# A change to a kernel

A Trainium2 kernel in Tile for eight cores. Each change is traced through the code before it is run; then its result is given, and at the end why.

## The inputs

From the reference program:

~~~python
D_MODEL = 1024
BATCH = 1
SEQ = 512
DEPTH = 2
HEAD_DIM = 64
GRID_W = 64
Q_BLOCK = 128
EPS = 1e-6
NEG_BIG = -1e30
F_MIN = 1e-6
A_HEADS = 6
A_KV_HEADS = 2
ROPE_THETA = 10000.0
B_HEADS = 4
B_KEY_DIM = 64
B_CHUNK = 64
C_HEADS = 6
C_KV_HEADS = 2
C_BRANCHES = ((128, 1), (512, 4), (2048, 16))
D_FF = 2816
CONV_W = 3
A_W = A_HEADS * HEAD_DIM
B_W = B_HEADS * HEAD_DIM
B_K = B_HEADS * B_KEY_DIM
C_W = C_HEADS * HEAD_DIM
MIX_W = A_W + B_W + C_W
SPLITS = (A_W, A_KV_HEADS * HEAD_DIM, A_KV_HEADS * HEAD_DIM,
          B_K, B_K, B_K, B_W, B_W,
          C_W, C_KV_HEADS * HEAD_DIM, C_KV_HEADS * HEAD_DIM)
IN_W = sum(SPLITS)
kernel_name = "hybrid_parallel_rope_hgrn2_dilated_encoder"
_drawn_inputs = setup_float32
def setup_float32(seed: int = 0) -> dict:
    key = jax.random.key(0)
    ks = jax.random.split(key, 20)
    nrm = lambda k, shape, s: jax.random.normal(k, shape, jnp.float32) * s
    return {
        "x": nrm(ks[0], (BATCH, SEQ, D_MODEL), 1.0),
        "c": nrm(ks[1], (BATCH, D_MODEL), 1.0),
        "w_ada": nrm(ks[2], (DEPTH, D_MODEL, 6 * D_MODEL), D_MODEL ** -0.5),
        "b_ada": nrm(ks[3], (DEPTH, 6 * D_MODEL), 0.01),
        "norm_g": 1.0 + nrm(ks[4], (DEPTH, 2, D_MODEL), 0.01),
        "w_in": nrm(ks[5], (DEPTH, D_MODEL, IN_W), D_MODEL ** -0.5),
        "a_q_norm": 1.0 + nrm(ks[6], (DEPTH, HEAD_DIM), 0.01),
        "a_k_norm": 1.0 + nrm(ks[7], (DEPTH, HEAD_DIM), 0.01),
        "b_lb": nrm(ks[8], (2, DEPTH, B_K), 0.5),
        "b_out_norm": 1.0 + nrm(ks[9], (DEPTH, HEAD_DIM), 0.01),
        "c_q_norm": 1.0 + nrm(ks[10], (DEPTH, HEAD_DIM), 0.01),
        "c_k_norm": 1.0 + nrm(ks[11], (DEPTH, HEAD_DIM), 0.01),
        "w_out": nrm(ks[12], (DEPTH, MIX_W, D_MODEL), MIX_W ** -0.5),
        "w_up": nrm(ks[13], (DEPTH, D_MODEL, 2 * D_FF), D_MODEL ** -0.5),
        "conv_w": nrm(ks[14], (DEPTH, CONV_W, 2 * D_FF), CONV_W ** -0.5),
        "conv_b": nrm(ks[15], (DEPTH, 2 * D_FF), 0.01),
        "w_down": nrm(ks[16], (DEPTH, D_FF, D_MODEL), D_FF ** -0.5),
    }
def setup_float32(seed=0):
    import zlib
    import numpy as np
    out = dict(_drawn_inputs(seed))
    spreads = {}
    factors = {'norm_g': 4.774,
     'a_q_norm': 8.0,
     'a_k_norm': 8.0,
     'b_out_norm': 8.0,
     'c_q_norm': 8.0,
     'c_k_norm': 8.0,
     'conv_b': 7.222}
    for name, (base, spread) in spreads.items():
        noise = np.random.default_rng([zlib.crc32(name.encode()), seed]).standard_normal(out[name].shape)
        drawn = base * np.exp(spread * noise) if base else spread * noise
        out[name] = __import__('jax').numpy.asarray(drawn.astype(out[name].dtype))
    for name, factor in factors.items():
        out[name] = (out[name] * factor).astype(out[name].dtype)
    return out
def setup_inputs():
    return {k: jnp.asarray(v).astype(jnp.bfloat16) for k, v in setup_float32(0).items()}
~~~

## The kernel

This version passes the check below. Parts that the changes do not touch are left out, as marked.

~~~python
import numpy as np
import concourse.bass as bass
from concourse import mybir
A = mybir.AluOpType
AF = mybir.ActivationFunctionType
AX = mybir.AxisListType
BF = mybir.dt.bfloat16
F32 = mybir.dt.float32
F16 = mybir.dt.float16
U8 = mybir.dt.uint8
ALL = [list(range(8))]
EPS = 1e-6
NEG = -1e30
FLOOR = float(np.log(1e-6) - np.log1p(-1e-6))
STRIP = 640
NSC = 9
def input_shard_spec():
    return {
        "w_ada": (None, None, ("core_a", "core_b", "hbm")),
        "b_ada": (None, ("core_a", "core_b", "hbm")),
    }
def _core_tables():
    inv = 10000.0 ** (-np.arange(0, 32, 2, dtype=np.float64) / 32)
    t = np.arange(512)
    def tab(ts):
        ar = (ts // 64)[:, None] * inv
        ac = (ts % 64)[:, None] * inv
        c = np.concatenate([np.cos(ar), np.cos(ar), np.cos(ac), np.cos(ac)], 1)
        s = np.concatenate([-np.sin(ar), np.sin(ar), -np.sin(ac), np.sin(ac)], 1)
        return c, s
# ... lines 31 to 57 left out
def _masks():
# ... lines 59 to 72 left out
    return out.reshape(2, 128, 256), side.reshape(2, 128, 768)
class _Tile:
    def __init__(self, make, prev, name):
        self.make, self.prev, self.name, self.t, self.acc = make, prev, name, None, []
    def __getitem__(self, k):
        if self.t is None:
            self.t = self.make()
        return self.t[k]
class _Op:
    __slots__ = ("engs", "cost", "fn", "deps", "succ", "dma", "cp", "left", "ready", "end", "inst", "n", "lat", "prio")
class _Plan:
    def __init__(self):
        self.ops, self.tags = [], {}
    def tile(self, pool, shape, dt, name, tag=None, n=1, **kw):
        tag = tag or name
        hist = self.tags.setdefault(tag, [])
        k = len(hist)
        prev = hist[k - n] if k >= n else None
        slot = f"{tag}_{k % n}"
        t = _Tile(lambda: pool.tile(shape, dt, name=f"{name}_{k}", tag=slot), prev, name)
        hist.append(t)
        return t
    def add(self, engs, cost, fn, r=(), w=(), after=(), dma=0.0, lat=0.0, prio=0.0):
        o = _Op()
        o.engs = engs if isinstance(engs, tuple) else (engs,)
        o.cost = cost if isinstance(cost, tuple) else (cost,) * len(o.engs)
        o.fn, o.dma, o.lat, o.n, o.succ, o.inst, o.prio = fn, dma, lat, len(self.ops), [], None, prio
        deps = set(a for a in after if a is not None)
        for keys, wr in ((r, False), (w, True)):
            for key in keys:
                t, sub = key if isinstance(key, tuple) else (key, None)
                for p, psub, pw in t.acc:
                    if (wr or pw) and (sub is None or psub is None or sub == psub):
                        deps.add(p)
                if t.prev is not None:
                    deps.update(p for p, _, _ in t.prev.acc)
        for keys, wr in ((r, False), (w, True)):
            for key in keys:
                t, sub = key if isinstance(key, tuple) else (key, None)
                t.acc.append((o, sub, wr))
        deps.discard(o)
        o.deps = list(deps)
        for d in deps:
            d.succ.append(o)
        self.ops.append(o)
        return o
    def run(self):
# ... lines 120 to 125 left out
        free = {}
        fifo = 0.0
        order = []
        while avail:
            best = None
            for o in avail:
                fin, st, e, c = min((max(free.get(e, 0.0), o.ready) + c, max(free.get(e, 0.0), o.ready), e, c)
                                    for e, c in zip(o.engs, o.cost))
                key = (st, -o.cp - o.prio, o.n)
                if best is None or key < best[0]:
                    best = (key, o, e, c, st)
            _, o, e, c, st = best
# ... lines 138 to 159 left out
        order.sort(key=lambda z: (z[0], z[1]))
# ... lines 161 to 165 left out
def kernel(tc, ins, outs):
# ... lines 167 to 179 left out
    V, S, G, T = nc.vector, nc.scalar, nc.gpsimd, nc.tensor
    ET = mybir.EngineType
    P = _Plan()
    DA = ("DVE", "ACT")
    with tc.sbuf_pool(name="sb", bufs=1) as sb, tc.psum_pool(name="ps", bufs=1) as pp, \
            tc.tile_pool(name="dr", bufs=1, space=bass.MemoryType.DRAM) as dp:
        def st(shape, dt, name, tag=None, n=1):
            return P.tile(sb, shape, dt, name, tag, n)
        def bank(tag, shape, dt=F32, n=1):
            full = [128, 512] if dt == F32 else [128, 1024]
            size = int(np.prod(shape[1:]))
            t = P.tile(pp, full, dt, "bank" + tag, "bank" + tag, n)
            pat = {1: None, 2: "p (a b) -> p a b", 3: "p (a b c) -> p a b c"}[len(shape) - 1]
            class _View:
                def __getitem__(self, k):
                    v = t[:, 0:size]
                    if pat:
                        v = v.rearrange(pat, **dict(zip("bc", shape[2:])))
                    return v[k]
            v = _View()
            v.key = t
            return v
        PSN = {"S": 2, "T": 2, "B": 2, "O": 1, "N": 1}
        def ps(tag, shape, dt=F32):
            return bank(tag + ("" if dt == F32 else ""), shape, dt, PSN[tag])
        def copy(e, o, i):
            return V.tensor_copy(o, i) if e == "DVE" else S.activation(o, i, AF.Copy)
        def mm8(outs_, lhs, rhs, n=8):
            for a in range(n):
                for o, l_, r_ in zip(outs_, lhs(a), rhs(a)):
                    T.matmul(o, lhsT=l_, rhs=r_, start=(a == 0), stop=(a == n - 1))
        def warm(n, after, rhs=None, key=None):
            pz = ps("S", [128, 512])
            def go(e):
                for _ in range(n):
                    i = T.matmul(pz[:], lhsT=idh[:], rhs=rhs() if rhs else side[:, 0:2, :].rearrange("p a b -> p (a b)"), start=True, stop=True)
                return i
            return P.add("PE", 0.23 * n, go, r=[idh, key or side], w=[pz.key], after=after)
        def load(dst, src, w, dma, r=(), after=(), eng="SP", dyn=False, gate=(), chain=False, prio=0.0):
            if chain:
                queued = dma
                for b_ in reversed(bulk):
                    if queued >= 2.5:
                        gate = tuple(gate) + (b_,)
                        break
                    queued += b_.dma
            def go(e):
                i = (nc.sync if e == "SP" else nc.scalar).dma_start(out=dst(), in_=src())
                for gt in gate:
                    if gt is not None:
                        tc.add_manual_dep(i.ins, gt.inst.ins.name,
                                          mybir.DependencyInfo(mybir.DependencyClass.Sync, mybir.DependencyReason.DATA),
                                          reason="load window")
                return i
            o = P.add(eng, 0.5 if dyn else 0.4, go, r=r, w=w, after=tuple(after) + tuple(gate) , dma=dma, prio=prio)
            if chain:
                bulk.append(o)
            return o
        def coll(sends, shared, r, w, dma, lat=0.0):
            def go(e):
                gr, sh = sends(), shared()
                with tc.collective(replica_groups=ALL, shared_outs=[t for ts in sh for t in ts], sems=len(gr)) as cc:
                    incs = []
                    for sem, bc in zip(cc.sems, gr):
                        inc = 0
                        for o, i, kw in bc:
                            inc += cc.remote_dma_broadcast_einops(o, i, remote_sem=sem, **kw)
                        incs.append(inc)
                    for sem, inc, ts in zip(cc.sems, incs, sh):
                        z = cc.wait_inc(sem, inc, acquire=ts)
                    return z
# ... lines 251 to 256 left out
        def load_ada(l, ks=range(4), gate=(), chain=False, ld=load, eng="SP"):
            if wada[l] is None:
                wada[l] = st([128, 8, 768], BF, f"wada{l}", "big")
            w = wada[l]
            for k in ks:
                ld(lambda k=k: w[:, 2 * k:2 * k + 2, :],
                   lambda k=k: ins["w_ada"][l].rearrange("(p a) n -> p a n", a=8)[:, 2 * k:2 * k + 2, :],
                   [(w, k)], 1.2, gate=gate, chain=chain, eng=eng)
# ... lines 265 to 290 left out
        WIN = [(512, 64, lambda: 640 + g * 64, 4), (448, 64, lambda: 896 + h * 256 + g * 64, 0),
# ... lines 292 to 294 left out
        def load_win(l, gates, chain=False, js=(1, 2, 3, 4, 5, 0, 6), load=load):
            if win[l] is None:
                win[l] = st([128, 8, 640], BF, f"win{l}", "win")
            w = win[l]
            wr = ins["w_in"][l].rearrange("(a p) n -> p a n", p=128)
            for j in js:
                o, n, src, key = WIN[j]
                load(lambda o=o, n=n: w[:, :, o:o + n], lambda n=n, src=src: wr[:, :, bass.ds(src(), n)],
                     [(w, (key, o))], 0.73 * n / 64, dyn=True, gate=gates, chain=chain)
        wkeys = lambda l, key: [(win[l], (k_, o)) for o, n, s_, k_ in WIN if k_ == key]
        eps = st([128, 4], F32, "eps")
        ones = st([128, 1], F32, "ones")
        o64 = st([128, 128], BF, "o64")
        idh = st([128, 128], F16, "idh")
        idb = st([128, 128], BF, "idb")
        Cc = st([128, 4, 64], F16, "Cc")
        def consts(e):
            V.memset(eps[:, 0:1], EPS)
            V.memset(eps[:, 2:3], -FLOOR)
            V.memset(eps[:, 3:4], 44.0)
            V.memset(eps[:, 1:2], EPS / 64.0)
# ... lines 316 to 321 left out
        ST = st([128, 2, 3, 64], F16, "ST")
        P.add("POOL", 0.35, lambda e: G.memset(ST[:], 0.0), w=[ST])
        P.add("DVE", 0.15, lambda e: V.tensor_copy(idh[:], idf()), r=[two], w=[idh])
        P.add("DVE", 0.15, lambda e: V.tensor_copy(idb[:], idf()), r=[two], w=[idb])
        X = st([128, 512], F32, "X")
        P.add("DVE", 0.3, lambda e: V.tensor_copy(X[:], xb[:]), r=[xb], w=[X])
        def rms_send(Gs, SH, gk, after=(), src=None):
            src = src or X
            xn = st([128, 512], F16, "xn")
            ss = st([128, 4], F32, "ss")
            sq_ = st([128, 256], F32, "rq", "sq")
            for c in range(2):
                cc = slice(256 * c, 256 * c + 256)
                P.add("ACT", 0.4, lambda e, c=c, cc=cc: S.activation(sq_[:], src[:, cc], AF.Square, accum_out=ss[:, 3 * c:3 * c + 1]),
                      r=[(src, c)], w=[sq_, (ss, 3 * c)], after=after)
            pm = ps("T", [128, 1])
            def pm_(e):
                for c in range(2):
                    i = T.matmul(pm[:], lhsT=c2(), rhs=ss[:, 3 * c:3 * c + 1], start=(c == 0), stop=(c == 1))
                return i
            pmo = P.add("PE", 0.4, pm_, r=[two, (ss, 0), (ss, 3)], w=[pm.key])
            P.add("ACT", 0.2, lambda e: S.activation(ss[:, 1:2], pm[:], AF.Ln, bias=eps[:, 0:1]), r=[pm.key, eps], w=[(ss, 1)])
            P.add("ACT", 0.2, lambda e: S.activation(ss[:, 2:3], ss[:, 1:2], AF.Exp, scale=-0.5), r=[(ss, 1)], w=[(ss, 2)])
# ... lines 345 to 347 left out
            for q in range(2):
                pt = ps("T", [128, 2, 128], F16)
                def tr(e, q=q, pt=pt):
                    for j in range(2):
                        T.transpose(pt[:, j, :], xn[:, 256 * q + 128 * j:256 * q + 128 * j + 128], idh[:])
                tro = P.add("PE", 0.25, tr, r=[(xn, q), idh], w=[pt.key])
                eng = ("DVE", "ACT")[q]
                for s in range(2):
# ... lines 356 to 362 left out
                            def ev(e, a=a, j=j, s=s, pt=pt):
                                o = hs[:, a].rearrange("p h f -> p (h f)")
                                i = pt[:, j, 64 * s:64 * s + 64]
                                if e == "DVE":
                                    return V.tensor_scalar(o, i, Gs(a), SH(a), op0=A.mult, op1=A.add)
                                return S.activation(o, i, AF.Identity, scale=Gs(a), bias=SH(a))
# ... lines 369 to 373 left out
        def gather(hs, name):
            hT = st([128, 8, 512], F16, name)
            def sends():
                hv = hT[:].rearrange("p a (h r f) -> p a h r f", h=2, r=8)
                return [[(hv[:, 4 * s:4 * s + 4, hh], hs[:, 4 * s:4 * s + 4, hh, :], dict(repeat="R p a f -> S p a R f"))
                         for hh in range(2)] for s in range(2)]
            o = coll(sends, lambda: [[hT[:, 4 * s:4 * s + 4, :]] for s in range(2)], [hs], [hT], 2.9)
            return hT, o
        def first_exchange(hs, m0, mg):
            hT = st([128, 8, 512], F16, "hTa")
            def sends():
                hv = hT[:].rearrange("p a (h r f) -> p a h r f", h=2, r=8)
                x = [[(hv[:, :, hh], hs[:, :, hh, :], dict(repeat="R p a f -> S p a R f"))] for hh in range(2)]
                return [x[0], ada_send(m0, mg), x[1]]
            coll(sends, lambda: [[hT[:, :, 0:256]], [mg[:]], [hT[:, :, 256:512]]], [hs, m0], [hT, mg], 3.0)
            return hT
# ... lines 390 to 404 left out
        def c_a(e):
            V.tensor_copy(cs[:], cT[:])
            return V.tensor_scalar(cw[:, :, 0], cs[:], -44.0, -1.0, op0=A.max, op1=A.mult)
        def c_b(e):
            S.activation(cw[:, :, 1], cw[:, :, 0], AF.Exp)
            S.activation(cw[:, :, 2], cw[:, :, 1], AF.Ln, bias=1.0)
            return S.activation(cw[:, :, 3], cw[:, :, 2], AF.Exp, scale=-1.0)
        def c_c(e):
            V.tensor_tensor(cs[:], cs[:], cw[:, :, 3], op=A.mult)
            V.tensor_copy(c16[:, :, 0], cs[:])
            return V.tensor_tensor(c16[:, :, 1], cs[:], c16[:, :, 0], op=A.subtract)
        P.add("DVE", 0.3, c_a, r=[cT], w=[cs, cw])
        P.add("ACT", 0.7, c_b, w=[cw])
        P.add("DVE", 0.5, c_c, r=[cw], w=[cs, c16])
        def ada(l, after=()):
            pa = ps("OT"[l], [128, 6, 2])
            for k in range(4):
                def mm(e, k=k):
                    for a in (2 * k, 2 * k + 1):
                        for j in range(6):
                            i = T.matmul(pa[:, j, :], lhsT=wada[l][:, a, 128 * j:128 * j + 128], rhs=c16[:, a, :],
                                         start=(a == 0 and j == 0), stop=(a == 7 and j == 5))
                    return i
# ... lines 428 to 431 left out
            def m_(e):
                V.tensor_tensor(m0[:, 0], pa[:, :, 0], vT[:, 32 + 6 * l:38 + 6 * l], op=A.add)
                return V.tensor_tensor(m0[:, 1], pa[:, :, 1], m0[:, 0], op=A.add)
            mo = P.add("DVE", 0.35, m_, r=[pa.key, (vT, 0)], w=[m0])
            return m0, mg, gs, mo
        def ada_send(m0, mg):
            return [(mg[:], m0[:, 1], dict(repeat="R p c -> S p R c"))]
        def ada_vec(l, m0, mg, gs, mo):
            m = lambda a, b: mg[:].rearrange("p r j -> p (r j)")[:, a:b]
            for i in range(2):
                P.add("DVE", 0.15, lambda e, i=i: V.scalar_tensor_tensor(
                    gs[:, i, :], m(8 + 24 * i, 16 + 24 * i), 1.0, vT[:, (2 * l + i) * 8:(2 * l + i) * 8 + 8],
                    op0=A.add, op1=A.mult), r=[mg, (vT, 0)], w=[(gs, i)])
            return m, gs, mg, mo
        def gate_rows(l, md):
# ... lines 447 to 449 left out
            dr = dp.tile([48, 128], F32, name=f"md{l}")
# ... lines 451 to 487 left out
        def lb_a(e):
            V.tensor_tensor(lbt[:, 2:3], vT[:, 44:45], vT[:, 45:46], op=A.subtract)
            return V.tensor_scalar(lbt[:, 2:3], lbt[:, 2:3], 80.0, None, op0=A.min)
        def lb_b(e):
            V.tensor_scalar(lbt[:, 3:4], lbt[:, 3:4], 1.0, None, op0=A.add)
            V.reciprocal(lbt[:, 0:1], lbt[:, 3:4])
            V.tensor_scalar(lbt[:, 1:2], lbt[:, 0:1], -1.0, 1.0, op0=A.mult, op1=A.add)
            return V.tensor_scalar(lbt[:, 2:3], lbt[:, 0:1], -1.0, 1e-6, op0=A.mult, op1=A.add)
        lbo = []
        def lower_bounds(after):
            P.add("DVE", 0.25, lb_a, r=[vT], w=[lbt], after=after)
            lbo.append(P.add("ACT", 0.2, lambda e: S.activation(lbt[:, 3:4], lbt[:, 2:3], AF.Exp), w=[lbt]))
            P.add("DVE", 0.4, lb_b, w=[lbt])
        gq = st([128, 2, 2, 64], F32, "gq")
        gt = st([128, 2, 2, 64], F32, "gt", "yd")
        def gq_(e):
            gv = gains[:].rearrange("p l (m k) d -> p l m k d", m=2)
            V.tensor_scalar(gt[:], gv[:, :, 0], sca(0), None, op0=A.mult)
            V.tensor_scalar(gq[:], gv[:, :, 1], sca(1), None, op0=A.mult)
            V.tensor_tensor(gq[:], gq[:], gt[:], op=A.add)
            return V.tensor_scalar(gq[:, :, 0, :], gq[:, :, 0, :], 0.125, None, op0=A.mult)
        P.add("DVE", 1.1, gq_, r=[gains, per], w=[gq, gt])
        CG, SG = [None, None], [None, None]
        def rope_gain(l, eng, after=()):
            E = {"DVE": V, "POOL": G}[eng]
# ... lines 513 to 516 left out
                def ropes(c):
                    if qk:
                        return rope()[:, c, 0:4, :]
                    return rope()[:, c, 4:6, :].unsqueeze(2).to_broadcast([128, 2, 3, 64])
                def cg(e, qk=qk, b0=b0, nb=nb):
                    if qk:
                        return E.tensor_tensor(CG[l][:, 0:4, :], rope()[:, 0, 0:4, :],
                                               gq[:, l, 1:2, :].to_broadcast([128, 4, 64]), op=A.mult)
                    for j in range(2):
                        i = E.tensor_tensor(CG[l][:, 4 + 3 * j:7 + 3 * j, :], rope()[:, 0, 4 + j:5 + j, :].to_broadcast([128, 3, 64]),
                                            gq[:, l, 0:1, :].to_broadcast([128, 3, 64]), op=A.mult)
                    return i
                P.add(eng, 0.5 if eng == "DVE" else 0.9, cg, r=[per, gq], w=[(CG[l], qk)], after=() if qk else after)
                w4 = lambda t: t.rearrange("p b (f x d) -> p b f x d", f=2, x=2)
                def sg(e, qk=qk):
                    for b in (range(4) if qk else (4, 7)):
                        n = 1 if qk else 3
                        rb = b if qk else 4 + (b - 4) // 3
                        for x in range(2):
                            o = SG[l][:, b, :].rearrange("p (f x d) -> p f x d", f=2, x=2)[:, :, x, :]
                            i = E.tensor_tensor(o, rope()[:, 1, rb, :].rearrange("p (f x d) -> p f x d", f=2, x=2)[:, :, x, :],
                                                gq[:, l, 1 - (1 if not qk else 0), :].rearrange("p (f x d) -> p f x d", f=2, x=2)[:, :, 1 - x, :],
                                                op=A.mult)
                        if n == 3:
                            i = E.tensor_copy(SG[l][:, b + 1:b + 3, :], SG[l][:, b:b + 1, :].to_broadcast([128, 2, 64]))
                    return i
                P.add(eng, 0.9 if eng == "DVE" else 2.0, sg, r=[per, gq], w=[(SG[l], qk)], after=() if qk else after)
        cvT = st([128, 3, 16], F32, "cvT")
        def conv_vectors():
            pc = ps("T", [128, 3, 16], BF)
            def pc_(e):
                for m in range(3):
                    i = T.transpose(pc[:, m, :], cvr[:, 128 * m:128 * m + 128], idb[0:16, 0:16])
                return i
            P.add("PE", 0.3, pc_, r=[cvr, idb], w=[pc.key])
            P.add("DVE", 0.2, lambda e: V.tensor_copy(cvT[:], pc[:]), r=[pc.key], w=[cvT])
        def load_wout(l, gates):
            wout[l] = t = st([128, 8, 1024], BF, f"wout{l}", "big")
            w = ins["w_out"][l]
            res = []
            for i, r0 in ((0, 0), (2, 640)):
                v = w[r0:r0 + 384, :].rearrange("(g q) n -> q g n", g=2)
                res.append(load(lambda i=i: t[:, i:i + 2, :], lambda v=v: v[0:128], [(t, i)], 1.6, gate=gates, chain=True))
                res.append(load(lambda i=i: t[0:64, 4 + i:6 + i, :], lambda v=v: v[128:192], [(t, 4 + i)], 0.8, gate=gates, chain=True))
            res.append(load(lambda: t[64:128, 4:8, :], lambda: w[384:640, :].rearrange("(g q) n -> q g n", g=4), [(t, 9)], 1.6, gate=gates, chain=True))
            return res
        def load_wup(l, gates):
            wup[l] = t = st([128, 8, 704], BF, f"wup{l}", "wup")
            w = ins["w_up"][l].rearrange("(a p) n -> p a n", p=128)
            return [load(lambda b=b: t[:, :, 352 * b:352 * b + 352], lambda b=b: w[:, :, bass.ds(pid * 352 + 2816 * b, 352)],
                         [(t, b)], 2.2, dyn=True, gate=gates, chain=True) for b in range(2)]
# ... lines 568 to 580 left out
        HI = slice(64, 128)
        WARM = (5, 4, 5, 12)
        def mixer(l, hT):
            W = win[l]
            pf = ps("B", [128, 256])
            pq = ps("B", [128, 256])
            def halves(pt, c0):
                def go(e):
                    for a in range(8):
                        for k in range(2):
                            i = T.matmul(pt[64 * k:64 * k + 64, :], lhsT=W[:, a, c0:c0 + 64], rhs=hT[:, a, 256 * k:256 * k + 256],
                                         start=(a == 0), stop=(a == 7))
                    return i
                return go
            first = P.add("PE", 1.3, halves(pf, 448), r=[hT] + wkeys(l, 0), w=[pf.key])
            pk = [ps("S", [128, 2, 192]) for _ in range(2)]
            pqa = ps("O", [128, 2, 192])
            for tt in range(4):
                def rows(e, tt=tt):
                    for a in range(8):
                        i = T.matmul(pk[tt // 2][:, tt % 2, :], lhsT=hT[:, a, 128 * tt:128 * tt + 128], rhs=W[:, a, 0:192],
                                     start=(a == 0), stop=(a == 7))
                    return i
                P.add("PE", 0.9, rows, r=[hT] + wkeys(l, 1), w=[(pk[tt // 2].key, tt % 2)])
            for j in range(2):
                def rowq(e, j=j):
                    for a in range(8):
                        i = T.matmul(pqa[:, j, :], lhsT=hT[:, a, bass.ds(h * 256 + 128 * j, 128)], rhs=W[:, a, 192:384],
                                     start=(a == 0), stop=(a == 7))
                    return i
                P.add("PE", 0.9, rowq, r=[hT] + wkeys(l, 2), w=[(pqa.key, j)])
            P.add("PE", 1.3, halves(pq, 512), r=[hT] + wkeys(l, 4), w=[pq.key])
            TT = lambda e: V if e == "DVE" else G
            xm = st([128, 256], F32, "xm")
# ... lines 615 to 639 left out
            QK = st([128, 10, 64], F32, "QK")
            VI = st([128, 4, 128], F16, "VI")
# ... lines 642 to 645 left out
            for n in range(2):
                P.add(DA, (0.35, 0.4), lambda e, n=n: copy(e, VI[:, 2 * n:2 * n + 2, :], pk[n][:, :, 64:192]), r=[pk[n].key], w=[(VI, n)])
            es = []
            bt = st([128, 1], F32, "bt")
# ... lines 650 to 654 left out
                    def yy(e, m=m, k=k, y=y):
                        if m == 256:
                            return V.tensor_scalar(y[:, k, :], Xs[:], sca(7), bt[:], op0=A.mult, op1=A.add)
                        vw = lambda t: t.rearrange("p (n x m) -> p n x m", x=2, m=m)
                        beta = vw(b[:])[:, :, 0, m - 1:m].to_broadcast([128, 128 // m, m])
                        V.tensor_tensor(vw(y[:, k, :])[:, :, 0, :], beta, vw(Xs[:])[:, :, 0, :], op=A.subtract)
                        return V.tensor_tensor(vw(y[:, k, :])[:, :, 1, :], vw(Xs[:])[:, :, 1, :], beta, op=A.subtract)
# ... lines 662 to 667 left out
                def kk_(e, n=n, ee=ee):
                    if n == 0:
                        return V.tensor_tensor(ee[:], ee[:], k16[:].unsqueeze(1).to_broadcast([128, 2, 256]), op=A.mult)
                    if n == 1:
                        V.tensor_tensor(ee[:, 0, :], ee[:, 0, :], k16[:], op=A.mult)
                        return V.tensor_tensor(ee[:, 1, :], ee[:, 1, :], ks[:, 0, :], op=A.mult)
                    return V.tensor_tensor(ee[:], ee[:], ks[:, 1:3, :], op=A.mult)
                P.add("DVE", 0.35 if n != 1 else 0.42, kk_, r=[k16] if n == 0 else [k16, ks] if n == 1 else [ks], w=[ee])
                es.append((qq, ee))
            yd = st([128, 256], F32, "yd8", "xm")
            v8 = lambda t: t[:].rearrange("p (n m) -> p n m", m=8)
            P.add("POOL", 0.6, lambda e: TT(e).tensor_tensor(v8(yd), v8(Xs), v8(b)[:, :, 3:4].to_broadcast([128, 32, 8]), op=A.subtract),
                  r=[Xs, b], w=[yd])
            ep = st([128, 256], F32, "ep")
            em = st([128, 256], F32, "em")
            P.add("ACT", 0.4, lambda e: S.activation(ep[:], yd[:], AF.Exp, scale=sca(5)), r=[yd, per], w=[ep])
            P.add("ACT", 0.4, lambda e: S.activation(em[:], yd[:], AF.Exp, scale=sca(6)), r=[yd, per], w=[em])
            P.add("POOL", 0.63, lambda e: TT(e).tensor_tensor(ep[:], ep[:], q16[:], op=A.mult), r=[q16], w=[ep])
            P.add("POOL", 0.63, lambda e: TT(e).tensor_tensor(em[:], em[:], k16[:], op=A.mult), r=[k16], w=[em])
            pg = ps("N", [128, 256])
            def pg_(e):
                for a in range(8):
                    i = T.matmul(pg[:], lhsT=W[:, a, 320:448], rhs=hT[:, a, bass.ds(h * 256, 256)], start=(a == 0), stop=(a == 7))
                return i
            P.add("PE", 1.0, pg_, r=[hT] + wkeys(l, 3) + wkeys(l, 2), w=[pg.key])
            bs = st([128, 8, 96], F16, "bs")
            gx = st([128, 256], F32, "gx")
            gb = st([128, 256], F32, "gb")
            P.add("ACT", 0.3, lambda e: S.activation(gx[HI, :], pg[HI, :], AF.Relu, bias=eps[HI, 3:4]), r=[pg.key, eps], w=[gx])
            P.add("ACT", 0.3, lambda e: S.activation(gb[HI, :], pg[HI, :], AF.Copy), r=[pg.key], w=[gb])
            P.add("ACT", 0.3, lambda e: S.activation(gx[HI, :], gx[HI, :], AF.Exp, scale=-1.0, bias=eps[HI, 3:4]), r=[eps], w=[gx])
            P.add("ACT", 0.3, lambda e: S.activation(gx[HI, :], gx[HI, :], AF.Ln, bias=1.0), w=[gx])
            P.add("ACT", 0.3, lambda e: S.activation(gx[HI, :], gx[HI, :], AF.Exp, scale=-1.0), w=[gx])
            P.add(("DVE", "POOL"), (0.35, 0.6), lambda e: TT(e).tensor_tensor(
                bs[HI, :, 64:96], gx[HI, :].rearrange("p (s f) -> p s f", f=32),
                gb[HI, :].rearrange("p (s f) -> p s f", f=32), op=A.mult), r=[gx, gb], w=[(bs, 1)])
            for grp in ((1, 2), (3, 0)):
                for k in range(2):
                    pl = ps("B", [128, 2, 2, 64])
                    lo_, hi_ = 64 * k, 64 * k + 64
                    def lev(e, grp=grp, k=k, pl=pl, lo_=lo_, hi_=hi_):
                        for x, n in enumerate(grp):
                            for blk in range(4):
                                c = slice(64 * blk, 64 * blk + 64)
                                if n == 0:
                                    lhs, rhs = em[lo_:hi_, c], ep[lo_:hi_, c]
                                else:
                                    qq, kk = es[(n - 1) // 2]
                                    lhs, rhs = kk[lo_:hi_, (n - 1) % 2, c], qq[lo_:hi_, (n - 1) % 2, c]
                                p0 = 64 * (blk % 2)
                                i = T.matmul(pl[p0:p0 + 64, x, blk // 2, :], lhsT=lhs, rhs=rhs, start=True, stop=True)
                        return i
                    P.add("PE", 0.5 if 0 not in grp else 0.9, lev, r=list(es[0]) if grp == (1, 2) else [em, ep] + list(es[1]), w=[pl.key])
                    for x, n in enumerate(grp):
                        P.add("DVE", 0.2, lambda e, x=x, n=n, k=k, pl=pl: V.copy_predicated(
                            Cc[:, 2 * k:2 * k + 2, :], masks[:, n:n + 1, :].to_broadcast([128, 2, 64]), pl[:, x]),
                            r=[pl.key, masks], w=[(Cc, k)])
            At = st([128, 4, 128], F16, "At")
            qq1, kk1 = es[1]
            for k in range(2):
                p64 = ps("B", [128, 2, 128])
                def s64(e, k=k, p64=p64):
                    for c in range(2):
                        sl = slice(128 * c, 128 * c + 128)
                        i = T.matmul(p64[:, c, :], lhsT=kk1[64 * k:64 * k + 64, 1, sl], rhs=qq1[64 * k:64 * k + 64, 1, sl], start=True, stop=True)
                    return i
                P.add("PE", 0.25, s64, r=[qq1, kk1], w=[p64.key])
                P.add(DA, (0.34, 0.3), lambda e, k=k, p64=p64: copy(e, At[:, 2 * k:2 * k + 2, :], p64[:]), r=[p64.key], w=[(At, k)])
            for z in range(2):
                def expand(e, z=z):
                    o, i = At[64 * z:64 * z + 64, :, 64 * z:64 * z + 64], Cc[64 * z:64 * z + 64, :, :]
                    return S.activation(o, i, AF.Copy) if e == "ACT" else TT(e).tensor_copy(o, i)
                P.add(("DVE", "ACT", "POOL"), (0.2, 0.35, 0.35), expand, r=[Cc], w=[At])
            qq2, kk2 = es[2]
            pkk = ps("T", [128, 2, 2, 128], F16)
            def tkk(e):
                for x in range(2):
                    for c in range(2):
                        i = T.transpose(pkk[:, x, c, :], kk2[:, x, 128 * c:128 * c + 128], idh[:])
                return i
            P.add("PE", 0.4, tkk, r=[kk2, idh], w=[pkk.key])
            kkT = st([128, 2, 2, 128], F16, "kkT")
            P.add(DA, (0.34, 0.5), lambda e: copy(e, kkT[:], pkk[:]), r=[pkk.key], w=[kkT])
            pS = ps("N", [128, 3, 64])
            def states(e):
                for k in range(2):
                    for c in range(2):
                        T.matmul(pS[64 * k:64 * k + 64, c, :], lhsT=kkT[:, 0, c, 64 * k:64 * k + 64], rhs=VI[:, 2 * k + c, 64:128], start=True, stop=True)
                for k in range(2):
                    for c in range(2):
                        i = T.matmul(pS[64 - 64 * k:128 - 64 * k, 2, :], lhsT=kkT[:, 1, c, 64 * k:64 * k + 64], rhs=VI[:, 2 * k + c, 64:128],
                                     start=(c == 0), stop=(c == 1))
                return i
            P.add("PE", 0.6, states, r=[kkT, VI], w=[pS.key])
            for k in range(2):
                P.add(("ACT", "DVE")[k], (0.3, 0.27)[k], lambda e, k=k: copy(e, ST[64 * k:64 * k + 64, k], pS[64 * k:64 * k + 64]), r=[pS.key], w=[(ST, k)])
            po = ps("B", [128, 512])
            def outs_(e):
                first = True
                for k in range(2):
                    T.matmul(po[HI, 256 * k:256 * k + 256], lhsT=ST[:, k, 2, :], rhs=qq2[:, 1, :], start=first, stop=False)
                    first = False
                    for c in range(2):
                        T.matmul(po[HI, 256 * k + 128 - 128 * c:256 * k + 256 - 128 * c], lhsT=ST[:, k, c, :],
                                 rhs=qq2[:, 0, 128 - 128 * c:256 - 128 * c], start=False, stop=False)
                    for i in (2 * k, 2 * k + 1):
                        z = T.matmul(po[HI, 128 * i:128 * i + 128], lhsT=VI[:, i, 64:128], rhs=At[:, i, :], start=False, stop=(i == 3))
                return z
            P.add("PE", 0.8, outs_, r=[VI, ST, qq2, At], w=[po.key])
            P.add("ACT", 0.5, lambda e: S.activation(bs[HI, :, 0:64].rearrange("p s (h f) -> p h s f", h=2),
                                                     po[HI, :].rearrange("p (h s f) -> p h s f", h=2, s=8), AF.Copy, scale=0.125),
# ... lines 779 to 785 left out
            QN = st([128, 10, 64], F16, "QN")
# ... lines 787 to 789 left out
            for u, sl, n, qk_keys in ((0, slice(0, 4), 4, [(QK, 0), (QK, 1)]), (1, slice(4, 10), 6, [(QK, 2)])):
# ... lines 791 to 795 left out
                def t2(e, sl=sl):
                    for x in range(2):
                        i = TT(e).tensor_tensor(w4(T2, sl)[:, :, x, :], w4(QK, sl)[:, :, 1 - x, :], w4(SG[l], sl)[:, :, x, :], op=A.mult)
                    return i
# ... lines 800 to 804 left out
                P.add("DVE", 0.75 * c, lambda e, sl=sl, n=n: V.tensor_tensor(QN[:, sl, :], T1[:, sl, :], s10[:, sl].unsqueeze(2).to_broadcast([128, n, 64]), op=A.mult),
                      r=[(T1, u), (s10, u)], w=[(QN, u)])
                pT = ps("T", [128, n, 128], F16)
                def trn(e, sl=sl, n=n, pT=pT):
                    for i in range(n):
                        z = T.transpose(pT[0:64, i, :], QN[:, sl.start + i, :], idh[:])
                    return z
                P.add("PE", 0.11 * n, trn, r=[(QN, u), idh], w=[pT.key])
                dst = kT if u == 0 else qT
                P.add(DA, (0.08 * n, 0.12 * n), lambda e, u=u, pT=pT: copy(
                    e, kT[:] if u == 0 else qT[:].rearrange("p a b -> p (a b)"), pT[0:64].rearrange("p a b -> p (a b)")), r=[pT.key], w=[dst])
            oXY = ps("O", [128, 2, 256])
            den = ps("N", [128, 2, 256])
            xs = st([128, 8, 32], F16, "xs")
            ys = st([64, 8, 32], F16, "ys")
            rd = st([128, 2, 256], F32, "rd")
            for j in range(2):
                for e3 in range(3):
                    sc = ps("S", [128, 512])
                    P.add("PE", 0.3, lambda e, j=j, e3=e3, sc=sc: T.matmul(sc[:], lhsT=qT[:, 3 * j + e3, :], rhs=kT[:], start=True, stop=True),
                          r=[qT, kT], w=[sc.key])
                    sm = st([128, 512], F32, "sm", n=3)
                    sv = st([128, 4], F32, "sv", n=3)
                    P.add("DVE", 0.63, lambda e, j=j, e3=e3, sc=sc, sm=sm, sv=sv: V.tensor_tensor_reduce(
                        sm[:], sc[:], strip[:, e3, 128 - 128 * j:640 - 128 * j], -1.0, 3e38, A.add, A.min, sv[:, 0:1]),
                        r=[sc.key, (strip, e3)], w=[sm, (sv, 0)])
                    pe = st([128, 512], F16, "pe", n=3)
                    P.add("ACT", 0.62, lambda e, sm=sm, pe=pe, sv=sv: S.activation(pe[:], sm[:], AF.Exp, scale=-1.0, bias=sv[:, 0:1]),
                          r=[sm, (sv, 0)], w=[pe])
                    pt = ps("T", [128, 4, 128], F16)
                    def tr4(e, pe=pe, pt=pt):
                        for i in range(4):
                            z = T.transpose(pt[:, i, :], pe[:, 128 * i:128 * i + 128], idh[:])
                        return z
                    P.add("PE", 0.43, tr4, r=[pe, idh], w=[pt.key])
                    PT = st([128, 4, 128], F16, "PT", n=3)
                    P.add(DA, (0.35, 0.5), lambda e, PT=PT, pt=pt: copy(e, PT[:].rearrange("p a b -> p (a b)"), pt[:].rearrange("p a b -> p (a b)")),
                          r=[pt.key], w=[PT])
                    def pvm(e, PT=PT, j=j, e3=e3):
                        p0, c0 = ((0, 0), (64, 0), (0, 128))[e3]
                        for t, lhs in ((oXY, lambda i: VI[:, i, 0:64]), (den, lambda i: on16[:])):
                            for i in range(4):
                                z = T.matmul(t[p0:p0 + 64, j, c0:c0 + 128], lhsT=lhs(i), rhs=PT[:, i, :], start=(i == 0), stop=(i == 3))
                        return z
                    if j:
                        warm(2, (last_pv,))
                    last_pv = P.add("PE", 0.6, pvm, r=[PT, VI, on16], w=[(oXY.key, (j, e3)), (den.key, (j, e3))])
                dk = [(den.key, (j, k)) for k in range(3)]
                ok = [(oXY.key, (j, k)) for k in range(3)]
                def lns(e, j=j):
                    S.activation(rd[:, j, 0:128], den[:, j, 0:128], AF.Ln)
                    S.activation(rd[0:64, j, 128:256], den[0:64, j, 128:256], AF.Ln)
                    S.activation(rd[:, j, 0:128], rd[:, j, 0:128], AF.Exp, scale=-1.0)
                    return S.activation(rd[0:64, j, 128:256], rd[0:64, j, 128:256], AF.Exp, scale=-1.0)
                P.add("ACT", 0.85, lns, r=dk, w=[(rd, j)])
                P.add("DVE", 0.25, lambda e, j=j: V.tensor_tensor(xs[:, 4 * j:4 * j + 4, :].rearrange("p s f -> p (s f)"), oXY[:, j, 0:128], rd[:, j, 0:128], op=A.mult),
                      r=ok + [(rd, j)], w=[(xs, j)])
                P.add("DVE", 0.25, lambda e, j=j: V.tensor_tensor(ys[:, 4 * j:4 * j + 4, :].rearrange("p s f -> p (s f)"), oXY[0:64, j, 128:256], rd[0:64, j, 128:256], op=A.mult),
                      r=ok + [(rd, j)], w=[(ys, j)])
            XT = st([128, 8, 32], F16, "XT")
            YT = st([128, 8, 32], F16, "YT")
# ... lines 866 to 873 left out
            P.add("ACT", 0.3, lambda e: S.activation(osq[HI], fl(of), AF.Square), r=[of], w=[osq])
            pm = ps("B", [128, 256])
            ofo = P.add("PE", 0.25, lambda e: T.matmul(pm[:], lhsT=o64[HI, :], rhs=osq[HI, :], start=True, stop=True), r=[o64, osq], w=[pm.key])
            P.add("ACT", 0.3, lambda e: S.activation(rl[HI], pm[HI], AF.Ln, bias=eps[HI, 1:2]), r=[pm.key, eps], w=[rl])
            P.add("ACT", 0.3, lambda e: S.activation(rl[HI], rl[HI], AF.Exp, scale=-0.5), w=[rl])
            P.add("DVE", 0.4, lambda e: V.scalar_tensor_tensor(fl(of), fl(of), vT[HI, 46 + l:47 + l], rl[HI], op0=A.mult, op1=A.mult),
                  r=[vT, rl], w=[of])
            P.add("DVE", 0.35, lambda e: V.tensor_tensor(YT[HI], of[HI].rearrange("p g (d f) -> p (g d) f", d=2), br[HI, :, 64:96], op=A.mult),
                  r=[of, br], w=[(YT, 1)])
            warm(WARM[0], (last_pv, ofo))
            pw = [ps(t, [128, 256]) for t in "ON"]
            for c in range(2):
                def proj(e, c=c):
                    for kt in range(8):
                        src = (XT if kt < 4 else YT)[:, 2 * (kt % 4):2 * (kt % 4) + 2, :].rearrange("p d f -> p (d f)")
                        for s in range(2):
                            i = T.matmul(pw[c][64 * s:64 * s + 64, :], lhsT=src, rhs=wout[l][:, kt, 512 * s + 256 * c:512 * s + 256 * c + 256],
                                         start=(kt == 0), stop=(kt == 7))
                    return i
                last_pj = P.add("PE", 1.0, proj, r=[XT, YT, wout[l]], w=[pw[c].key])
            warm(WARM[1], (last_pj,))
            return pw, first, xa
        def resid(pw, gr, i):
            t = st([128, 512], F32, "rt", "yd")
            for c in range(2):
                cc = slice(256 * c, 256 * c + 256)
                P.add("DVE", 0.35, lambda e, c=c, cc=cc: V.tensor_tensor(t[:, cc], pw[c][:], gr[:, i, cc], op=A.mult),
                      r=[pw[c].key, (gr, (i, 0)), (gr, (i, 1))], w=[(t, c)])
                P.add("DVE", 0.35, lambda e, cc=cc: V.tensor_tensor(X[:, cc], t[:, cc], X[:, cc], op=A.add), r=[(t, c)], w=[(X, c)])
        def ffn(l, hT, before):
            FT = []
            pre = P.add("ACT", 1.28, lambda e: S.preload_act_table_set("silu_and_others"), after=before)
            cv = lambda m, kind, b, n: (lambda c: cvT[0:n, m, c:c + 1])(6 * l + kind * 2 + b if kind < 3 else 12 + 2 * l + b)
            last = None
            pus = [ps("BS"[b], [128, 512]) for _ in range(3) for b in range(2)]
            for i_, s in ((0, 0), (1, 0), (2, 0), (0, 1), (1, 1), (2, 1), (3, 0), (3, 1), (4, 0), (4, 1), (5, 0), (5, 1)):
                m, b = i_ // 2, i_ % 2
                n = 128 if m < 2 else 96
                def up(e, m=m, n=n, b=b, s=s, pu=pus[i_]):
                    for a in range(4 * s, 4 * s + 4):
                        i = T.matmul(pu[0:n, :], lhsT=wup[l][:, a, 352 * b + 128 * m:352 * b + 128 * m + n], rhs=hT[:, a, :],
                                     start=(a == 0), stop=(a == 7))
                    return i
                P.add("PE", 1.0, up, r=[hT, (wup[l], b)], w=[pus[i_].key], prio=1e5 - 1e3 * len(P.ops) / 100)
            for m in range(3):
                n = 128 if m < 2 else 96
# ... lines 920 to 925 left out
                    def taps(e, m=m, b=b, n=n, c1=c1, pu=pu):
                        V.scalar_tensor_tensor(c1[0:n, 1:512], pu[0:n, 0:511], cv(m, 0, b, n), c1[0:n, 1:512], op0=A.mult, op1=A.add)
                        return V.scalar_tensor_tensor(c1[0:n, 0:511], pu[0:n, 1:512], cv(m, 2, b, n), c1[0:n, 0:511], op0=A.mult, op1=A.add)
                    P.add("DVE", 1.25, taps, r=[pu.key, cvT], w=[c1])
                    cs_.append(c1)
                sl = st([128, 512], F16, "sl", n=1)
                P.add("ACT", 0.5, lambda e, n=n, sl=sl, c=cs_[0]: S.activation(sl[0:n, :], c[0:n, :], AF.Silu), r=[cs_[0]], w=[sl], after=(pre,))
                ac = st([128, 512], F16, "ac", f"qq{m}")
                last = P.ops[-1]
# ... lines 935 to 941 left out
                FT.append(ft)
            post = P.add("ACT", 1.28, lambda e: S.preload_act_table_set("natural_log_exp_and_others"), after=(last,))
            pd = [ps(t, [128, 256]) for t in "ON"]
            for m in range(3):
                n = 128 if m < 2 else 96
                for c in range(2):
                    def down(e, m=m, n=n, c=c):
                        for r in range(8):
                            for s in range(2):
                                o = 512 * s + 256 * c
                                i = T.matmul(pd[c][64 * s:64 * s + 64, :], lhsT=FT[m][0:n, r, :], rhs=wdn[l][0:n, m, r, o:o + 256],
                                             start=(m == 0 and r == 0), stop=(m == 2 and r == 7))
                        return i
                    dn = P.add("PE", 0.95, down, r=[FT[m]] + [(wdn[l], (m, k)) for k in range(4)], w=[pd[c].key])
                if m == 1 and l == 0:
                    a1 = ada(1, (dn,))
# ... lines 958 to 965 left out
                    def md(e, a=a):
                        if e == "ACT":
                            return S.activation(h1[:, a, :], xg0[:, a, :], AF.Identity, scale=gs[:, 0, a:a + 1], bias=m(a, a + 1))
                        return V.tensor_scalar(h1[:, a, :], xg0[:, a, :], gs[:, 0, a:a + 1], m(a, a + 1), op0=A.mult, op1=A.add)
# ... lines 970 to 1017 left out
~~~

## The check

Each version is built for the chip and then run in the instruction-level simulator with its race detector on. The run must end, and the outputs must be finite and agree with the reference within bounds. A version can fail by a data race, a semaphore race, a deadlock, NaN or inf, wrong values, a read of memory that it has not written, or a refusal by the build. The simulator fills memory that was never written with NaN and refuses most reads of bytes that still belong to an earlier tile. Tile gives a tile its slot at its first write; tiles of one tag take their slots in the order in which the code first writes them, while other ready work may be reordered; a deadlock over slots is found when the kernel is built.

## Change 1, to the kernel above

~~~diff
--- before.py
+++ after.py
@@ -198,6 +198,11 @@
                     return v[k]
             v = _View()
             v.key = t
+            class _Flat:
+                key = t
+                def __getitem__(self, k):
+                    return t[:, 0:size][k]
+            v.flat = _Flat()
             return v
         PSN = {"S": 2, "T": 2, "B": 2, "O": 1, "N": 1}
         def ps(tag, shape, dt=F32):
@@ -208,8 +213,8 @@
             for a in range(n):
                 for o, l_, r_ in zip(outs_, lhs(a), rhs(a)):
                     T.matmul(o, lhsT=l_, rhs=r_, start=(a == 0), stop=(a == n - 1))
-        def warm(n, after, rhs=None, key=None):
-            pz = ps("S", [128, 512])
+        def warm(n, after, rhs=None, key=None, into=None):
+            pz = into or ps("S", [128, 512])
             def go(e):
                 for _ in range(n):
                     i = T.matmul(pz[:], lhsT=idh[:], rhs=rhs() if rhs else side[:, 0:2, :].rearrange("p a b -> p (a b)"), start=True, stop=True)
@@ -689,7 +694,7 @@
                 for a in range(8):
                     i = T.matmul(pg[:], lhsT=W[:, a, 320:448], rhs=hT[:, a, bass.ds(h * 256, 256)], start=(a == 0), stop=(a == 7))
                 return i
-            P.add("PE", 1.0, pg_, r=[hT] + wkeys(l, 3) + wkeys(l, 2), w=[pg.key])
+            pgo = P.add("PE", 1.0, pg_, r=[hT] + wkeys(l, 3) + wkeys(l, 2), w=[pg.key])
             bs = st([128, 8, 96], F16, "bs")
             gx = st([128, 256], F32, "gx")
             gb = st([128, 256], F32, "gb")
@@ -705,6 +710,8 @@
                 for k in range(2):
                     pl = ps("B", [128, 2, 2, 64])
                     lo_, hi_ = 64 * k, 64 * k + 64
+                    if grp == (1, 2):
+                        warm(3 - k, (pgo,), into=pl.flat)
                     def lev(e, grp=grp, k=k, pl=pl, lo_=lo_, hi_=hi_):
                         for x, n in enumerate(grp):
                             for blk in range(4):
@@ -745,7 +752,7 @@
                     for c in range(2):
                         i = T.transpose(pkk[:, x, c, :], kk2[:, x, 128 * c:128 * c + 128], idh[:])
                 return i
-            P.add("PE", 0.4, tkk, r=[kk2, idh], w=[pkk.key])
+            tko = P.add("PE", 0.4, tkk, r=[kk2, idh], w=[pkk.key])
             kkT = st([128, 2, 2, 128], F16, "kkT")
             P.add(DA, (0.34, 0.5), lambda e: copy(e, kkT[:], pkk[:]), r=[pkk.key], w=[kkT])
             pS = ps("N", [128, 3, 64])
@@ -758,7 +765,7 @@
                         i = T.matmul(pS[64 - 64 * k:128 - 64 * k, 2, :], lhsT=kkT[:, 1, c, 64 * k:64 * k + 64], rhs=VI[:, 2 * k + c, 64:128],
                                      start=(c == 0), stop=(c == 1))
                 return i
-            P.add("PE", 0.6, states, r=[kkT, VI], w=[pS.key])
+            sto = P.add("PE", 0.6, states, r=[kkT, VI], w=[pS.key])
             for k in range(2):
                 P.add(("ACT", "DVE")[k], (0.3, 0.27)[k], lambda e, k=k: copy(e, ST[64 * k:64 * k + 64, k], pS[64 * k:64 * k + 64]), r=[pS.key], w=[(ST, k)])
             po = ps("B", [128, 512])
@@ -821,6 +828,8 @@
             for j in range(2):
                 for e3 in range(3):
                     sc = ps("S", [128, 512])
+                    wn, wa = (((5, pgo), (5, tko), (2, sto)), ((2, None), (2, None), (2, None)))[j][e3]
+                    warm(wn, (wa,), into=sc)
                     P.add("PE", 0.3, lambda e, j=j, e3=e3, sc=sc: T.matmul(sc[:], lhsT=qT[:, 3 * j + e3, :], rhs=kT[:], start=True, stop=True),
                           r=[qT, kT], w=[sc.key])
                     sm = st([128, 512], F32, "sm", n=3)
@@ -846,8 +855,6 @@
                             for i in range(4):
                                 z = T.matmul(t[p0:p0 + 64, j, c0:c0 + 128], lhsT=lhs(i), rhs=PT[:, i, :], start=(i == 0), stop=(i == 3))
                         return z
-                    if j:
-                        warm(2, (last_pv,))
                     last_pv = P.add("PE", 0.6, pvm, r=[PT, VI, on16], w=[(oXY.key, (j, e3)), (den.key, (j, e3))])
                 dk = [(den.key, (j, k)) for k in range(3)]
                 ok = [(oXY.key, (j, k)) for k in range(3)]
~~~

### Trace

1. The hunks, in the diff's order.
 - `bank`: adds class `_Flat` with `key = t` and `__getitem__` returning `t[:, 0:size][k]`, stored as `v.flat`.
 - `warm`: a new argument `into`; `pz = into or ps("S", [128, 512])`.
 - `pg_`: its op gets the name `pgo`. Bank tag N.
 - Level loop: for `grp == (1, 2)`, `warm(3 - k, (pgo,), into=pl.flat)`, into a B bank of shape [128, 2, 2, 64].
 - `tkk` and `states`: their ops get the names `tko` and `sto`.
 - Attention loop: `warm(wn, (wa,), into=sc)` before each score matmul. S banks, shape [128, 512].
 - Attention loop: `if j: warm(2, (last_pv,))` goes, and with it three S tiles per layer.

2. `_Flat` as Python. `key = t` stands in a class body inside a function; nothing in that body assigns `t`, so the name resolves to the enclosing `t`, the `_Tile`. `size` and `t` in the method are closure variables, and `t[:, 0:size]` goes through `_Tile.__getitem__`, which makes the tile on first use. `into or ps(...)` tests truth: `_View` and `_Flat` define neither `__len__` nor `__bool__`, so both are true and no stray S tile is created. `pz.key` exists on both: `v.key = t` for the view, the class attribute for the flat one. All names resolve.

3. New op names. `pgo`, `tko` and `sto` are assigned in `mixer` in the same call, all before the attention loop, and `pgo` before the level loop. The `after` tuple may hold `None`: `deps = set(a for a in after if a is not None)` drops it, which covers the three `j == 1` warms. `last_pv` is still assigned by the last pass of the loop, before `warm(WARM[0], (last_pv, ofo))`. Every dependency points to an op added earlier, so the plan's graph has no cycle.

4. The attention warms, in shapes. `sc = ps("S", [128, 512])` gives `size` = 512 and a pattern of None, so `sc[:]` is `t[:, 0:512]`, 512 fp32 columns, exactly one 2 KiB bank. The moving operand is `side[:, 0:2, :].rearrange("p a b -> p (a b)")`. What is its width? The creation of `side` is left out. `_masks` returns the source as `side.reshape(2, 128, 768)`, so each half holds 768 values per partition; a three-part split of 256 gives 2 x 256 = 512. The existing warm writes the same expression into `ps("S", [128, 512])`, a 512-column output, and the cost of 0.23 us per matmul fits 512 columns at 2.4 GHz (0.213 us). So the width is 512, and it matches `sc[:]`.

5. The attention warms, in order and content. For j=0, e3=0 the five warm matmuls write all of `sc`, then `T.matmul(sc[:], ..., start=True, stop=True)` writes the same 512 columns. Could the fillers' sums remain? The score matmul starts a new group with `start=True`, which clears the written-bits over the bank and overwrites; the Trainium skill states that matmuls start and complete in program order, so the scores land last. The read by `tensor_tensor_reduce` depends on `sc.key` and so on both writers. The middle trip j=0, e3=2 uses two warms after `sto`; the last, j=1, e3=2, two with no `after`. The same three lines apply each time.

6. The S ring. With PSN 2, `pk[0]` and `pk[1]` take one slot each, then the `sc` tiles alternate. Does a warm that is now early in a bank overtake a reader of the bank's former tile? `deps.update(p for p, _, _ in t.prev.acc)` adds every access of the tile two back. For the first `sc`, that is a `pk` tile, whose value copies are added before. The copies into `QK` stand in lines 642 to 645, which are left out but come earlier in the code. For the third `sc`, prev is the first `sc`, with its reduction recorded. The removed warms held S tiles that no op read; the waits they took with them were on `last_pv` and on the accesses of the S tile two back, and no consumer used either.

7. The level warms, in order. `pl` for k=0 has prev `pf`, for k=1 prev `pq`, in the two B slots. The warm is the first access of each and waits for the accesses of prev. Then `lev` writes with `start=True` all 128 partitions through `p0` 0 and 64, `x` 0 and 1, `blk // 2` 0 and 1, so every element read by `copy_predicated` is rewritten. Order is sound.

8. The level warms, in shapes. `pl = ps("B", [128, 2, 2, 64])` reaches `size = int(np.prod(shape[1:]))` = 2 x 2 x 64 = 256. `pl.flat[:]` is therefore `t[:, 0:256][:]`, [128, 256]. The warm passes no `rhs`, so the matmul is

 `T.matmul(pz[:], lhsT=idh[:], rhs=side[:, 0:2, :]...)`

 with output [128, 256], stationary [128, 128] and moving [128, 512] by step 4. Does something narrow the moving operand? `warm` has only the default branch for `rhs=None`, and the call gives `into` and no `rhs`. Nothing narrows it.

9. Could step 4 be wrong, with `side[:, 0:2, :]` flattening to 256 (768 as 6 x 128)? Then `pl.flat` would fit, but `sc[:]` and the unchanged warms into [128, 512] would not. One expression feeds outputs of 256 and of 512 columns in this version, so at least one pairing is unequal whichever split holds, and the passing kernel holds only the 512 pairing.

10. What does an unequal pair do? A matmul computes `lhsT.T @ rhs`: 128 x 512 from these operands, one output column per moving column. The output access pattern names 256. Every other printed matmul agrees in width, for example `pm[:]` of 1 with `ss` of 1, and `pg[:]` of 256 with a `hT` slice of 256. A plain matmul, the form used here, whose output pattern and moving pattern count differently is not well-formed; the place for that to be caught is when `P.run` calls `go` and the operands are built. The Trainium skill does not say how this builder words such a test. The case holds for k=0 with three matmuls and k=1 with two, in both layers.

11. Remaining places. `idh` is F16 and `side` already served as its partner, so dtypes are unchanged. SBUF use does not change, and no bank tag is added. Removing the old warms leaves S tiles for the end-of-mixer warms and for `ffn`'s S banks, all with prev dependencies.

12. Weighing. The attention warms, the ring order and the names close. The one fault is the filler into `pl.flat`, 512 moving columns against 256 output columns; it lies in an unconditional call, is met on every schedule, and arises while the instruction is built, before any run. The forecast is a refusal by the build on the operand shapes. The remaining doubt is that the builder's shape test and the creation of `side` are not printed.

Verdict before the run: the build refuses it (chance of passing: 9 in 100).

### Result

The version was refused by the build.

~~~text
AssertionError: matmul output free dimension mismatch: expected 512 (rhs free dimension), but got 256
~~~

## Trying a fix

Step 8 found this fault: 512 is the moving width of `side[:, 0:2, :]`, 256 is `pl.flat[:]`. A repair must supply equal widths; giving `_Flat` the whole 512-column tile keeps the filler's length, and `into=sc` is already 512 wide.

~~~diff
--- before.py
+++ after.py
@@ -202,5 +202,5 @@
                 key = t
                 def __getitem__(self, k):
-                    return t[:, 0:size][k]
+                    return t[k]
             v.flat = _Flat()
             return v
~~~

Output and moving operand now both have 512 columns, one fp32 bank. The filler also writes columns 256 to 511, which nothing reads; `lev` rewrites columns 0 to 255 with `start=True` afterwards, in PE order. No tile or dependency is added. The remaining risk is a fault behind the refusal, such as the earlier first writes into the B and S banks meeting a left-out reader. Chance of passing: 87 in 100.

The patched version passed the check.

The run confirms that the width mismatch was what stopped the build, and that no second fault lay behind it under this check; the patched version was not run on a chip. The patch cures the fault and gives up no part of the change. `_Flat` now ignores `size`, so `flat` addresses the whole bank tile. Another place to mend was the level call, with an `rhs` narrowed to 256 columns.

## Why change 1 failed

The rule is that a plain matmul's output, the form used here, must have as many free columns as its moving operand. It comes from the build's message, and it agrees with the Trainium skill's account of a matmul as `lhsT.T @ rhs`. Before the change, `warm` always made its own destination with `ps("S", [128, 512])`, so its default operand always met an output of its own width.

On a chip. The build refuses this version, so no program exists and nothing reaches a chip.

The trace in hindsight. Steps 8 to 10 decided it, and they hold on the point of the two widths. Step 4 had no printed definition of `side` and inferred its width from the `_masks` return and the old warm's output; the message confirms it. Step 10 relied on an unprinted operand test; the message shows that the build makes it. Step 6 rested partly on left-out lines 642 to 645. Step 7 rested on left-out lines too: the readers of `pf` and `pq` are not printed, and that no other B tile comes between them and `pl` cannot be read from the printed code. The patched version keeps every warm and the S ring, and it passed, which agrees with what steps 5 to 7 concluded on their order.

To carry over. When a matmul helper with a fixed default moving operand is given a new destination, compare the destination view's column count with that operand's; a flattened view sized from the tile's logical shape can be narrower than the bank behind it.
